# A change to a kernel

A Trainium2 kernel in raw Bass. Each change is traced through the code before it is run; then its result is given, and at the end why.

## The inputs

From the reference program:

~~~python
D_MODEL = 1024
BATCH = 1
SEQ = 512
DEPTH = 4
DEC_BATCH = 1
DEC_SEQ = 32
PAST_LEN = 256
CHUNK = 64
EPS = 1e-6
NEG_INF = -1e30
MIXER_PATTERN = ('gla', 'band_attn', 'rglru')
GLA_HEADS = 4
GLA_DK = D_MODEL // 2 // GLA_HEADS
GLA_DV = D_MODEL // GLA_HEADS
GLA_GATE_RANK = 16
GLA_GATE_TAU = 16.0
GLA_IN = 2 * GLA_HEADS * GLA_DK + 2 * GLA_HEADS * GLA_DV
ATT_HEADS = 16
ATT_DH = D_MODEL // ATT_HEADS
ATT_PREV_CHUNKS = 8
ATT_BAND = ATT_PREV_CHUNKS * CHUNK
ATT_MAX_REL = 128
LRU_WIDTH = ((4 * D_MODEL // 3 + 255) // 256) * 256
LRU_BLOCKS = 16
LRU_BLOCK = LRU_WIDTH // LRU_BLOCKS
CONV_WIDTH = 4
LRU_C = 8.0
D_FF = ((8 * D_MODEL // 3 + 255) // 256) * 256
kernel_name = 'hybrid_streaming_encoder_step'
~~~

The reference program's inputs, by name, type and shape:

~~~text
x_prompt: float32 [1, 512, 1024]
x_sample: float32 [1, 32, 1024]
state_l0_gla: float32 [1, 4, 128, 256]
cache_l1_k: float32 [1, 256, 16, 64]
cache_l1_v: float32 [1, 256, 16, 64]
state_l2_h: float32 [1, 1536]
state_l2_conv: float32 [1, 3, 1536]
state_l3_gla: float32 [1, 4, 128, 256]
l0_norm_mix: float32 [1024]
l0_gla_w_in: float32 [1024, 3072]
l0_gla_w_gate_a: float32 [1024, 16]
l0_gla_w_gate_b: float32 [16, 512]
l0_gla_b_gate: float32 [512]
l0_gla_head_norm: float32 [256]
l0_gla_w_out: float32 [1024, 1024]
l0_norm_ffn: float32 [1024]
l0_ffn_w_in: float32 [1024, 5632]
l0_ffn_w_out: float32 [2816, 1024]
l1_norm_mix: float32 [1024]
l1_att_w_qkv: float32 [1024, 3072]
l1_att_rel_bias: float32 [16, 257]
l1_att_w_out: float32 [1024, 1024]
l1_norm_ffn: float32 [1024]
l1_ffn_w_in: float32 [1024, 5632]
l1_ffn_w_out: float32 [2816, 1024]
l2_norm_mix: float32 [1024]
l2_lru_w_in: float32 [1024, 3072]
l2_lru_conv_w: float32 [4, 1536]
l2_lru_conv_b: float32 [1536]
l2_lru_w_rgate: float32 [16, 96, 96]
l2_lru_b_rgate: float32 [1536]
l2_lru_w_igate: float32 [16, 96, 96]
l2_lru_b_igate: float32 [1536]
l2_lru_lambda: float32 [1536]
l2_lru_w_out: float32 [1536, 1024]
l2_norm_ffn: float32 [1024]
l2_ffn_w_in: float32 [1024, 5632]
l2_ffn_w_out: float32 [2816, 1024]
l3_norm_mix: float32 [1024]
l3_gla_w_in: float32 [1024, 3072]
l3_gla_w_gate_a: float32 [1024, 16]
l3_gla_w_gate_b: float32 [16, 512]
l3_gla_b_gate: float32 [512]
l3_gla_head_norm: float32 [256]
l3_gla_w_out: float32 [1024, 1024]
l3_norm_ffn: float32 [1024]
l3_ffn_w_in: float32 [1024, 5632]
l3_ffn_w_out: float32 [2816, 1024]
final_norm: float32 [1024]
~~~

## The kernel

This version passes the check below. Parts that the changes do not touch are left out, as marked.

~~~python
from contextlib import ExitStack
import concourse.bass as bass
from concourse import mybir
F32 = mybir.dt.float32
F32R = mybir.dt.float32r
U32 = mybir.dt.uint32
ALU = mybir.AluOpType
ACT = mybir.ActivationFunctionType
AX = mybir.AxisListType
ds = bass.ds
P = 128
D_MODEL, SEQ, DEC_SEQ, PAST = 1024, 512, 32, 256
TOK = SEQ + DEC_SEQ
HALF = TOK // 2
XT = D_MODEL // P
# ... lines 16 to 21 stand in the diff
VT = GLA_DV // P
ATT_HEADS, ATT_DH, MAX_REL = 16, 64, 128
PAIRS = ATT_HEADS // 2
# ... lines 25 to 28 left out
ALL, SAMPLE = slice(0, P), slice(P - DEC_SEQ, P)
PAIR_STEPS = 3 * XT
WARM_UP = 23
SUM_AT, SPREAD_AT = 6, 2
# ... lines 33 to 58 left out
KMAX = 12
VEC_A = [("l0_norm_mix", XT), ("l0_norm_ffn", XT), ("l1_norm_mix", XT), ("l1_norm_ffn", XT),
# ... lines 61 to 63 left out
VEC_B = [("l2_lru_conv_b", LT), ("l2_lru_b_rgate", LT), ("l2_lru_b_igate", LT), ("l2_lru_lambda", LT),
         ("state_l2_h", LT), ("l2_lru_conv_w", CONV_W * LT)]
VEC_C = [("state_l2_conv", CPAD * LT)]
def columns(vectors):
    at, out = 0, {}
# ... lines 69 to 72 left out
COL_A, ROWS_A = columns(VEC_A)
COL_B, ROWS_B = columns(VEC_B)
COL_C, ROWS_C = columns(VEC_C)
# ... lines 76 to 79 left out
    at, base = 0, {}
# ... lines 81 to 86 left out
def encoder_step(nc, d, o, layers=4):
    base, total_blocks = schedule(layers)
    stat_of, n_stat = {}, 0
# ... lines 90 to 98 left out
    with ctx:
        def sb(name, shape, dt=F32, c=ctx):
            return c.enter_context(nc.sbuf_tensor(name, shape, dt))
        def sem(name):
            return ctx.enter_context(nc.semaphore(name))
        x = sb("x", [P, XT, TOK])
        xg_hi = sb("xg_hi", [P, XT, TOK], F32R)
        xg_lo = sb("xg_lo", [P, XT, TOK], F32R)
        raw = [sb(f"raw{s}", [P, KMAX, P]) for s in range(2)]
        w_hi = [sb(f"w_hi{s}", [P, KMAX, P], F32R) for s in range(2)]
        w_lo = [sb(f"w_lo{s}", [P, KMAX, P], F32R) for s in range(2)]
        ident = sb("ident", [P, P])
        mean_x = sb("mean_x", [P, 1])
        mean_h = sb("mean_h", [P, P])
        eps = sb("eps", [P, 1])
        vec_a = sb("vec_a", [P, ROWS_A])
        vec_b = sb("vec_b", [P, ROWS_B])
        vec_c = sb("vec_c", [P, ROWS_C])
# ... lines 117 to 121 left out
        rstd = sb("rstd", [P, TOK])
# ... lines 123 to 131 left out
        def make_start(a):
            return dict(x_rows=a("x_rows", [P, QT + 1, D_MODEL]), vec_rows=a("vec_rows", [P, 3, P]),
# ... lines 134 to 137 left out
            return dict(h_hi=a("h_hi", [P, FH, TOK], F32R), h_lo=a("h_lo", [P, FH, TOK], F32R),
                        g=a("ffn_g", [P, TOK]), sg=a("ffn_sg", [P, TOK]), u=a("ffn_u", [P, TOK]))
        def make_gla(a):
# ... lines 141 to 151 stand in the diff
                     y_hi=a("gla_y_hi", [P, XT, TOK], F32R))
            with ExitStack() as c:
                b["on"] = sb("gla_on", [P, XT, TOK], F32, c)
            b["y_lo"] = a("gla_y_lo", [P, XT, TOK], F32R)
            return b
        def make_att(a):
            b = {n: [a(f"att_{n}{c}", [P, TOK]) for c in range(2)] for n in ("q", "k", "v")}
            b.update(y_hi=a("att_y_hi", [P, XT, TOK], F32R), y_lo=a("att_y_lo", [P, XT, TOK], F32R),
# ... lines 160 to 181 left out
        ST, FF, GL, AT, LR, EN = (with_region(m) for m in
                                  (make_start, make_ffn, make_gla, make_att, make_lru, make_end))
        slot = [ctx.enter_context(nc.psum_tensor(f"slot{s}", [P, 2, 512], F32)) for s in range(2)]
        aux = [ctx.enter_context(nc.psum_tensor(f"aux{i}", [P, 2, 512], F32)) for i in range(2)]
        A0, A1, A2, A3 = (aux[i // 2][:, i % 2, :] for i in range(4))
        def halves(ap):
            return ap.rearrange("p (a n) -> p a n", a=2)
        def one(t, m, cols=slice(0, TOK), rows=slice(0, P)):
            return t[rows, ds(m, 1), cols].rearrange("p a n -> p (a n)")
        bias_dram = nc.dram_tensor("bias_scratch", (ATT_HEADS, BT_ROW), F32).ap()
        s_vec, s_rel, s_bs = sem("vec_rows_in"), sem("rel_in"), sem("bias_stored")
        s_xr, s_g0 = [sem(f"x_rows_in{t}") for t in range(QT + 1)], sem("first_gain_in")
        s_wz, s_xs, s_x0a, s_rsq = sem("warm_zero"), sem("x_sample"), sem("x_start_act"), sem("row_squares")
        s_cd, s_cp, s_row = sem("const_vector"), sem("const_pool"), sem("bias_rows")
        s_vt, s_vc = sem("vectors_turned"), sem("vectors_ready")
        s_raw = [sem(f"raw_in{s}") for s in range(2)]
        s_hi, s_lo, s_mm, s_free = sem("w_hi"), sem("w_lo"), sem("block_done"), sem("block_read")
        s_xt, s_x0, s_xhi, s_xlo = sem("x_turned"), sem("x_start"), sem("xg_hi"), sem("xg_lo")
        s_xsq, s_xad, s_sq = sem("x_square"), sem("square_added"), sem("squares_summed")
        s_st1, s_rms, s_inv, s_st2, s_rstd = (sem(n) for n in ("mean_mm", "rms", "inv_rms", "inv_spread", "inv_ready"))
        s_sg, s_h, s_hhi, s_hlo = sem("ffn_silu"), sem("ffn_h"), sem("h_hi"), sem("h_lo")
        s_wb, s_gm, s_z, s_abs, s_exp, s_ln, s_mn, s_g, s_b, s_e, s_df, s_ekd = (sem("gla_" + n) for n in (
            "gate_b_in", "gate_mm", "z", "abs", "exp", "ln", "min", "g", "cumsum", "exps", "diff", "exp_kd"))
        s_qe, s_ke, s_kd, s_vtm, s_vte, s_kdm, s_kde, s_atm, s_ate, s_um, s_s, s_om, s_oe, s_sil = (sem("gla_" + n) for n in (
# ... lines 206 to 211 stand in the diff
        s_kc = [sem(f"att_cache_in{c}") for c in range(2)]
        s_btm, s_tm, s_te, s_kvo, s_sm, s_sc, s_p, s_iv, s_pn, s_ptm, s_pte, s_pvm, s_ahi, s_alo = (
            sem("att_" + n) for n in ("bias_masked", "turned", "turned_read", "kv_out", "score_mm",
                                      "score", "prob", "inv_sum", "prob_normed", "prob_turned", "prob_read",
                                      "pv_mm", "y_hi", "y_lo"))
        s_last, s_lastx = sem("att_last_pair_mm"), sem("att_last_pair_added")
        s_pad, s_gw0, s_gin, s_gelu, s_cst, s_c0, s_tap, s_tail, s_gmm, s_gsg, s_th, s_ta, s_w, s_sqr, s_ix, s_u, s_scan, s_htail = (
            sem("lru_" + n) for n in ("pad", "gate_zero", "gate_in", "gelu", "conv_state", "conv0", "taps", "x_tail",
                                      "gate_mm", "sigmoid", "tanh", "exps", "w", "sqrt", "ix", "u", "scan", "h_tail"))
        s_lyv, s_lyhi, s_lylo, s_tlm, s_tlr, s_tlo, s_le, s_l = (sem("lru_" + n) for n in (
            "y", "y_hi", "y_lo", "tail_turned", "tail_rows", "tail_out", "lam_exp", "lam"))
        s_xf, s_ym, s_ye, s_yd, s_ya, s_yo, s_lab = (sem(n) for n in (
            "end_x_gain", "end_turned", "end_rows", "end_scaled_dve", "end_scaled_act", "y_out", "lam_abs"))
        s_go, s_lst, s_p0, s_tri, s_hp = (sem(n) for n in ("go_ones", "lam_steps", "pool_consts", "tri", "head_square"))
# ... lines 226 to 255 left out
        def norm_no(i, name):
            if name == "mix_out":
                return stat_of[i, "ffn"]
            return stat_of[i + 1, "mix"] if i < last else stat_of["final"]
        def next_k(i, name):
            n = ORDER.index(name) + 1
# ... lines 262 to 264 left out
                return None
            return "low" if MIXERS[i + 1] == "gla" else XT
# ... lines 267 to 273 stand in the diff
            sp.dma_start(ST["x_rows"][SAMPLE, QT, :], d["x_sample"][0]).then_inc(s_xr[QT], 16)
            for t in range(QT):
                sp.dma_start(ST["x_rows"][:, t, :], d["x_prompt"][0, t * P:(t + 1) * P, :]).then_inc(s_xr[t], 16)
            def load_vectors():
                for v, vectors in enumerate((VEC_A, VEC_B, VEC_C)):
                    at = 0
                    for name, rows in vectors:
                        src = d[name]
                        form = {1: "(c p) -> c p", 2: "b (c p) -> (b c) p", 3: "a b (c p) -> (a b c) p"}[len(src.shape)]
                        sp.dma_start(ST["vec_rows"][at:at + rows, v, :], src.rearrange(form, p=P)).then_inc(s_vec, 16)
                        at += rows
            def load(b, par, src, kt):
                if not (isinstance(b, int) and b < 2):
                    sp.wait_ge(s_lo, b - 1)
                sp.dma_start(raw[par][:, 0:kt, :], src).then_inc(s_raw[par], 16)
# ... lines 289 to 303 left out
            for i in range(layers):
                pre, kind = f"l{i}_", MIXERS[i]
                b0 = base[i, "mix_in"]
                if kind == "gla":
                    gl = gla_no[i]
                    w, p0 = w3(pre + "gla_w_in"), b0 % 2
                    if b0:
                        sp.wait_ge(s_lo, b0 - 1)
# ... lines 312 to 317 left out
                    def store_states(h):
                        sp.wait_ge(s_s, (h + (4 * gl + 1)) * (NCHUNK + 1))
                        for n, src in zip((2, 3) if gl == 0 else (12, 13), (GL["s"][:, NCHUNK - 1, :], GL["s_out"][:, :])):
                            sp.dma_start(o[n][0, h, :, :], src).then_inc(s_sout, 16)
# ... lines 322 to 337 left out
                elif kind == "att":
# ... lines 339 to 348 left out
                    def store_kv(j):
                        sp.wait_ge(s_te, 3 * j + 3)
                        for n, src in ((4, AT["k_t"]), (5, AT["v_t"])):
                            dst = o[n].rearrange("a (t p) h e -> (a p) t (h e)", p=P)
                            sp.dma_start(dst[:, :, j * P:(j + 1) * P], src[:, 0:QT, :]).then_inc(s_kvo, 16)
                            dst = o[n + 2].rearrange("a t h e -> (a t) (h e)")
# ... lines 355 to 395 left out
                if kind == "lru":
                    sp.wait_ge(s_tlr, 1)
                    for n, r0, r1 in ((9, 0, 3), (11, 3, 6), (8, 6, 7), (10, 7, 8)):
                        dst = (o[n][0] if r1 <= 6 else o[n]).rearrange("c (n p) -> (c n) p", p=P)
                        sp.dma_start(dst, LR["tail_rows"][r0 * LT:r1 * LT, :]).then_inc(s_tlo, 16)
# ... lines 401 to 421 left out
        def _(act):
            act.dma_start(ST["gain_rows"][P - DEC_SEQ:P - DEC_SEQ + XT, :], d["l0_norm_mix"].rearrange("(c p) -> c p", p=P)).then_inc(s_g0, 16)
            act.dma_start(raw[0][:, 0, :].rearrange("p (k n) -> p k n", k=XT), w3("l0_gla_w_gate_a")).then_inc(s_raw[0], 16)
            def split(b, par, kt):
                if kt is None:
                    return
                act.wait_ge(s_raw[par], (b - par) * 8 + 16)
# ... lines 429 to 436 stand in the diff
                act.activation(one(xg_hi, m), one(x, m), ACT.Copy, scale=gain(norm, m)).then_inc(s_xhi, 1)
            def x_square(k, m, par, first=False):
# ... lines 439 to 449 left out
                act.activation(sq_x[par][:, :], one(x, m), ACT.Square).then_inc(s_xsq, 1)
            def stat(k):
                act.wait_ge(s_st1, k)
                act.activation(rms5[:, :], A2[:, 480:481 + QT], ACT.Sqrt, bias=eps[:, 0:1]).then_inc(s_rms, 1)
            act.wait_ge(s_cd, 1)
            for n, t in enumerate((QT, *range(QT))):
                rows = SAMPLE if t == QT else ALL
                act.wait_ge(s_xr[t], 16)
# ... lines 458 to 463 stand in the diff
                act.activation(x[:, m, 0:SEQ], X_BANKS[m], ACT.Copy).then_inc(s_x0a, 1)
            def x_part(m):
                if m in X_BY_ACT:
                    act.wait_ge(s_x0a, X_BY_ACT.index(m) + 1)
                else:
                    act.wait_ge(s_x0, len([n for n in range(m) if n not in X_BY_ACT]) + 1)
# ... lines 470 to 472 left out
            x_copy(3)
            x_part(2)
# ... lines 475 to 489 stand in the diff
                act.activation(lam_t[0][:, :], lam_t[0][:, :], ACT.Exp, scale=-1.0).then_inc(s_le, 1)
            def gla(i, b0):
# ... lines 492 to 515 left out
                def kd_rows(h):
# ... lines 517 to 519 left out
                    act.activation(GL["kd_t"][:, 0:QT, :], A3[:, :].rearrange("p (t n) -> p t n", n=P),
                                   ACT.Copy).then_inc(s_kde, 1)
# ... lines 522 to 549 left out
                def silu(m):
                    act.wait_ge(s_free, b0 + R0 + m + 1)
                    act.activation(GL["r"][:, m % 2, :], GL["r"][:, m % 2, :], ACT.Silu).then_inc(s_sil, 1)
                def y_split(m):
                    act.wait_ge(s_yv, gl * XT + m + 1)
                    act.activation(GL["y_hi"][:, m, :], GL["yv"][:, :], ACT.Copy).then_inc(s_yhi, 1)
                def head_step(h, n):
# ... lines 557 to 562 left out
                    if n in (38, 40):
                        v_rows(h, (38, 40).index(n))
                    if n in (58, 62):
                        o_read(h, (58, 62).index(n))
                    if n == 67:
                        head_rms(h)
                if b0:
# ... lines 570 to 575 stand in the diff
                        split(b0 + b + 1, (b0 + b + 1) % 2, XT)
                    if k == 2 and b > R0:
                        silu(b - 1 - R0)
# ... lines 579 to 584 left out
            def attention(i, b0):
# ... lines 586 to 594 left out
                def rows_out(j, n):
# ... lines 596 to 599 left out
                    if n < 2:
                        dst = AT["k_t"] if n == 0 else AT["v_t"]
# ... lines 602 to 676 left out
            def lru(i, b0):
# ... lines 678 to 689 left out
                def sigmoid(g, m):
                    t, dst = m // 2, (LR["r"], LR["i"])[m % 2]
# ... lines 692 to 796 left out
            for i in range(layers):
# ... lines 798 to 800 left out
                for hf in range(2):
                    b0, q0 = base[i, f"up{hf}"], (2 * i + hf) * FH
                    def up(t, first, nxt):
# ... lines 804 to 806 left out
                        act.wait_ge(s_free, b0 + t * 2 + 1)
# ... lines 808 to 810 left out
                        act.activation(one(FF["h_hi"], t), FF["u"][:, :], ACT.Copy).then_inc(s_hhi, 1)
# ... lines 812 to 821 left out
            act.wait_ge(s_inv, stat_of["final"] + 1)
            act.wait_ge(s_ye, XT)
            for h, cols in enumerate(END_HALVES):
                act.activation(EN["rows"][:, 3, cols], EN["rows"][:, 3, cols], ACT.Copy, scale=inv5[:, 3:4]).then_inc(s_ya, 1)
# ... lines 826 to 828 left out
        def _(dve):
            dve.memset(w_lo[0][:, 0, :].bitcast(F32), 0.0)
            dve.memset(w_lo[1][:, 0:4, :].bitcast(F32), 0.0).then_inc(s_wz, 1)
            dve.memset(mean_x[:, :], 1.0 / D_MODEL)
# ... lines 833 to 838 left out
            def split(b, par, kt):
                if kt is None:
# ... lines 841 to 849 stand in the diff
            def last_square(k):
                dve.wait_ge(s_xsq, XT * k)
                dve.wait_ge(s_xad, (XT - 2) * k)
                dve.tensor_tensor(sq_sum[:, :], sq_sum[:, :], sq_x[(XT - 1) % 2][:, :], ALU.add).then_inc(s_sq, 1)
            def xg_split(m, norm, u):
                dve.wait_ge(s_xhi, u + 1)
                dve.scalar_tensor_tensor(one(xg_lo, m), one(x, m), gain(norm, m), one(xg_hi, m).bitcast(F32),
                                         ALU.mult, ALU.subtract).then_inc(s_xlo, 1)
            def read(b, par, dst, rows=P):
                dve.wait_ge(s_mm, b + 1)
# ... lines 860 to 867 stand in the diff
                dve.wait_ge(s_rstd, k + 1)
            dve.wait_ge(s_xt, 1)
            dve.tensor_copy(x[:, :, SEQ:TOK], A3[:, 0:XT * DEC_SEQ].rearrange("p (m n) -> p m n", n=DEC_SEQ)).then_inc(s_xs, 1)
            dve.tensor_copy(vec_a[:, 0:XT], A3[:, XT * DEC_SEQ:XT * DEC_SEQ + XT]).then_inc(s_vc, 1)
            def x_copy(m):
                dve.wait_ge(s_xt, m + 2)
                dve.tensor_copy(x[:, m, 0:SEQ], X_BANKS[m]).then_inc(s_x0, 1)
            def x_rest(m):
                xg_split(m, "l0_norm_mix", m)
            x_copy(0)
            x_copy(1)
            split(0, 0, "low")
            x_rest(0)
            x_copy(2)
# ... lines 882 to 898 stand in the diff
                done = 0
                def step(ins):
# ... lines 901 to 924 left out
                dve.tensor_tensor(lru_c8[:, :], low[:, :], tmp[:, :], ALU.add).then_inc(s_l, 1)
                dve.wait_ge(s_l, 1)
                dve.tensor_scalar(lru_c16[:, :], lru_c8[:, :], 2.0, None, ALU.mult).then_inc(s_l, 1)
            def gla(i, b0):
                gl = gla_no[i]
                bg, hn = COL_A[f"l{i}_gla_b_gate"], COL_A[f"l{i}_gla_head_norm"]
                def take(n):
                    b = b0 + n
                    if n < R0:
# ... lines 934 to 941 left out
                        dst = (GL["q"][:, :], GL["k"][:, :], GL["v"][:, 0, :], GL["v"][:, 1, :])[j]
                    else:
                        dst = GL["r"][:, (n - R0) % 2, :]
# ... lines 945 to 988 left out
                def state(h, c):
# ... lines 990 to 992 left out
                    if c == NCHUNK:
                        dve.wait_ge(s_sin, q * 16 + 16)
                        dve.wait_ge(s_sout, q * 32)
# ... lines 996 to 1010 left out
                    dve.scalar_tensor_tensor(GL["on"][:, 2 * h + j, :], GL["o"][:, j, :], vec_a[:, hn + j:hn + j + 1],
                                             GL["inv"][:, :], ALU.mult, ALU.mult).then_inc(s_on, 1)
# ... lines 1013 to 1016 left out
                def y_rest(m):
                    dve.wait_ge(s_yhi, gl * XT + m + 1)
                    dve.tensor_tensor(GL["y_lo"][:, m, :], GL["yv"][:, :], GL["y_hi"][:, m, :].bitcast(F32),
                                      ALU.subtract).then_inc(s_ylo, 1)
                def head_step(h, n):
# ... lines 1022 to 1036 left out
                    if n == 69:
                        head_inv(h)
                    if n in (70, 71):
# ... lines 1040 to 1051 stand in the diff
                        take(b - 1)
                    if k == 2:
                        split(b0 + b + 1, (b0 + b + 1) % 2, XT)
# ... lines 1055 to 1063 left out
            def attention(i, b0):
                def take(n):
                    b, (j, part) = b0 + n, (n // 3, n % 3)
                    dst = AT[("q", "k", "v")[part]][j % 2]
# ... lines 1068 to 1072 left out
                    else:
                        dve.wait_ge(s_mm, b + 1)
                        dve.scalar_tensor_tensor(halves(dst[:, ::-1]), slot[b % 2][:, :, 0:HALF], -ATT_DH ** -0.5,
                                                 halves(rstd[:, :]), ALU.mult, ALU.mult).then_inc(s_free, 1)
# ... lines 1077 to 1287 left out
            for i in range(layers):
# ... lines 1289 to 1291 left out
                for hf in range(2):
                    b0, q0 = base[i, f"up{hf}"], (2 * i + hf) * FH
                    def up(t, first, nxt):
# ... lines 1295 to 1305 left out
                        dve.tensor_tensor(one(FF["h_lo"], t), FF["u"][:, :], one(FF["h_hi"], t).bitcast(F32),
                                          ALU.subtract).then_inc(s_hlo, 1)
# ... lines 1308 to 1315 left out
            dve.wait_ge(s_rms, stat_of["final"] + 1)
            dve.reciprocal(inv5[:, :], rms5[:, :]).then_inc(s_inv, 1)
            dve.wait_ge(s_inv, stat_of["final"] + 1)
# ... lines 1319 to 1321 left out
                    dve.tensor_scalar(EN["rows"][:, t, cols], EN["rows"][:, t, cols], inv5[:, t:t + 1], None,
                                      ALU.mult).then_inc(s_yd, 1)
        @block.tensor
        def _(pe):
            def turn(out, in_, at=0):
                rows = slice(at, at + in_.shape[0])
                return pe.transpose(out, in_, ident[rows, rows])
            pe.wait_ge(s_wz, 1)
# ... lines 1330 to 1338 left out
            turn(A3[:, XT * DEC_SEQ:XT * DEC_SEQ + XT], ST["gain_rows"][P - DEC_SEQ:P - DEC_SEQ + XT, :], P - DEC_SEQ)
            pe.wait_ge(s_xr[QT], 16)
            for m in range(XT):
                ins = turn(A3[:, m * DEC_SEQ:(m + 1) * DEC_SEQ], ST["x_rows"][SAMPLE, QT, m * P:(m + 1) * P], P - DEC_SEQ)
            ins.then_inc(s_xt, 1)
            for t in range(QT):
                pe.wait_ge(s_xr[t], 16)
                for m in range(XT):
                    if t == 0 and m == XT - 1:
                        pe.wait_ge(s_vc, 1)
                    ins = turn(X_BANKS[m][:, t * P:(t + 1) * P], ST["x_rows"][:, t, m * P:(m + 1) * P])
# ... lines 1350 to 1360 stand in the diff
                        ins = pe.matmul(slot[par][:, hf, 0:HALF], w[par][:, k, :], a[:, k, hf * HALF:(hf + 1) * HALF],
                                        start=(k == 0 and at == 0), stop=(k == kt - 1 and at == 2))
                return ins
# ... lines 1364 to 1370 stand in the diff
            def mm_block(b, par, kt, hi, lo, ready=None, hooks={}, between=None, low=False):
                pe.wait_ge(s_lo, b + 1)
                if not (isinstance(b, int) and b < 2):
                    pe.wait_ge(s_free, b - 1)
                for k in range(kt):
                    if k in hooks:
                        hooks[k]()
                    if ready:
                        pe.wait_ge(ready[0], ready[1](k))
                    ins = low_step(par, k) if low else k_step(par, k, kt, hi, lo)
                    if k == kt - 1:
                        ins.then_inc(s_mm, 1)
                    if between:
                        between(k)
            def stat_sum(k, mean):
                pe.wait_ge(s_sq, k)
                for t in range(QT + 1):
                    cols = slice(t * P, (t + 1) * P) if t < QT else slice(TOK - P, TOK)
                    ins = pe.matmul(A2[:, 480 + t:481 + t], sq_sum[:, cols], mean[:, 0:1], start=True, stop=True)
# ... lines 1390 to 1416 stand in the diff
                    wb = GL["wb"][:, h * P:(h + 1) * P]
                    pe.matmul(A2[:, 0:HALF], wb, GL["low"][:, 0:HALF], start=True, stop=True)
                    pe.matmul(A3[:, 0:HALF], wb, GL["low"][:, HALF:TOK], start=True, stop=True).then_inc(s_gm, 1)
                def turn_kd(h):
# ... lines 1421 to 1423 left out
                    for t in range(QT):
                        ins = turn(A3[:, t * P:(t + 1) * P], GL["kd"][:, t * P:(t + 1) * P])
# ... lines 1426 to 1439 left out
                def turn_v(h, j):
                    q = h + 4 * gl
                    pe.wait_ge(s_free, b0 + 4 * h + 4 + j)
                    pe.wait_ge(s_hrt, q)
                    for t in range(QT):
                        ins = turn((A0, A1)[j][:, t * P:(t + 1) * P], GL["v"][:, j, t * P:(t + 1) * P])
                    if j:
                        pe.wait_ge(s_kde, q + 1)
                        turn(A3[0:DEC_SEQ, 0:P], GL["v"][:, 0, SEQ:TOK])
                        turn(A3[0:DEC_SEQ, P:2 * P], GL["v"][:, 1, SEQ:TOK])
                        ins = turn(A3[0:DEC_SEQ, 2 * P:3 * P], GL["kd"][:, SEQ:TOK])
                    ins.then_inc(s_vtm, 1)
                def outer(h, c):
                    q = h + 4 * gl
                    rows = slice(c % 2 * CHUNK, c % 2 * CHUNK + (CHUNK if c < NCHUNK else DEC_SEQ))
                    if c == NCHUNK:
                        pe.wait_ge(s_vte, 2 * q + 2)
                    if c == 1:
                        pe.wait_ge(s_ate, 2 * q + 2)
                        if h < GLA_HEADS - 1:
                            pe.wait_ge(s_z, q + 2)
                    if 3 <= c < NCHUNK:
                        pe.wait_ge(s_s, q * (NCHUNK + 1) + (c - 2 if c < 7 else 7))
                    pe.matmul(OUTER_BANK[c][:, 0:GLA_DV], GL["kd_t"][rows, c // 2, :], GL["v_t"][rows, c // 2, :],
                              start=True, stop=True).then_inc(s_um, 1)
                def out(h, j, t):
                    q, bank, vj = h + 4 * gl, (A0, A1)[j], slice(j * P, (j + 1) * P)
                    qe = GL["qe"][h % 2]
                    if j == 0:
                        pe.wait_ge(s_s, q * (NCHUNK + 1) + max(5, 2 * t + 2))
                    elif t == 0:
                        pe.wait_ge(s_s, (q + 1) * (NCHUNK + 1))
                        for n in range(VT):
                            cols, vn = slice(n * DEC_SEQ, (n + 1) * DEC_SEQ), slice(n * P, (n + 1) * P)
                            pe.matmul(A2[:, cols], GL["v_t"][0:DEC_SEQ, QT, vn], GL["at_s"][:, :], start=True, stop=False)
                            pe.matmul(A2[:, cols], s_in[:, vn], qe[:, SEQ:TOK], start=False, stop=True)
                    ins = pe.matmul(bank[:, t * P:(t + 1) * P], GL["v_t"][:, t, vj], GL["at"][:, t, :], start=True, stop=False)
                    for c in (2 * t, 2 * t + 1):
                        if c:
                            cols = slice(c * CHUNK, (c + 1) * CHUNK)
                            ins = pe.matmul(bank[:, cols], GL["s"][:, c - 1, vj], qe[:, cols], start=False, stop=bool(c % 2))
                    if t == QT - 1:
                        ins.then_inc(s_om, 1)
                def mean_sq(h):
                    pe.wait_ge(s_hp, h + 4 * gl + 1)
                    pe.matmul(A0[:, :], mean_h[:, :], GL["sq0"][:, 0:SEQ], start=True, stop=True)
                    pe.matmul(A1[:, 0:DEC_SEQ], mean_h[:, :], GL["sq0"][:, SEQ:TOK], start=True, stop=True).then_inc(s_hst, 1)
# ... lines 1487 to 1512 stand in the diff
                            head_step(h, n)
                    return step
                for b in range(2, GLA_BLOCKS):
                    mm_block(b0 + b, (b0 + b) % 2, XT, xg_hi, xg_lo, between=steps(b))
                return GL["y_hi"], GL["y_lo"], (s_ylo, lambda n: gl * XT + n + 1)
            def attention(i, b0):
                def scores(j, t):
                    z, (q, k) = j * ITEMS + t, (AT["q"][j % 2], AT["k"][j % 2])
                    if t == 0:
                        pe.wait_ge(s_free, b0 + 3 * j + 3)
# ... lines 1523 to 1714 left out
        def _(pool):
            pool.memset(ident[:, :], 0.0).then_inc(s_p0, 1)
            pool.memset(ST["tri_f"][:, :], 1.0).then_inc(s_p0, 1)
            pool.memset(ST["bias_rows"][:, :], -1.0).then_inc(s_p0, 1)
# ... lines 1719 to 1721 left out
            pool.affine_select(ST["tri_f"][:, :], ST["tri_f"][:, :], pattern=[[1, P]], compare_op=ALU.is_ge, fill=0.0, base=0,
                               channel_multiplier=-1).then_inc(s_p0, 1)
            pool.wait_ge(s_p0, 4)
            pool.memset(ST["tri_f"][0:CHUNK, CHUNK:P], 0.0).then_inc(s_p0, 1)
            pool.wait_ge(s_p0, 5)
            pool.tensor_copy(tri[:, :], ST["tri_f"][:, :]).then_inc(s_tri, 1)
            flat = SEQ - 1 - MAX_REL
            pool.dma_start(ST["rel_rev"][:, :], d["rel_rev"][:, 0:REL - 1]).then_inc(s_rel, 16)
            pool.wait_ge(s_rel, 16)
            pool.tensor_scalar(ST["bias_rows"][:, 0:flat], ST["bias_rows"][:, 0:flat], ST["rel_rev"][:, 0:1], None, ALU.mult)
            pool.tensor_scalar(ST["bias_rows"][:, flat:flat + REL - 1], ST["rel_rev"][:, :], -1.0, None,
# ... lines 1733 to 1738 stand in the diff
                    pool.wait_ge(s_xsq, m + (XT * (k - 1) + 1))
                    if m > 1:
                        pool.wait_ge(s_xad, m + ((XT - 2) * (k - 1) - 1))
                    pool.tensor_tensor(sq_sum[:, :], sq_sum[:, :], sq_x[par][:, :], ALU.add).then_inc(s_xad, 1)
# ... lines 1743 to 1745 left out
                            pool.wait_ge(ready, count)
                    add(m, m % 2)
# ... lines 1748 to 1755 stand in the diff
                    pool.wait_ge(s_e, q + 1)
                    pool.wait_ge(s_atm, q)
# ... lines 1758 to 1762 left out
                def squares(h):
                    q = h + 4 * gl
                    pool.wait_ge(s_oe, 2 * q + 2)
                    pool.tensor_tensor(GL["sq0"][:, :], GL["sq0"][:, :], GL["sq1"][:, :], ALU.add).then_inc(s_hp, 1)
                for h in range(GLA_HEADS):
                    keys(h)
# ... lines 1769 to 1775 stand in the diff
                    pool.wait_ge(s_bt[j % 2], (j // 2 + 1) * 16)
                    pool.memset(AT["bias"][j % 2][CHUNK:P, :, SEQ - CHUNK:SEQ], -NEG_INF).then_inc(s_btm, 1)
                return ((s_kvo, 64 * PAIRS),)
            def lru(i, b0):
                conv_state = vec_c[:, :].rearrange("p (r c) -> p r c", c=LT)
                pool.wait_ge(s_mm, b0 + 1)
                pool.memset(LR["gate_w"][:, :, :, :], 0.0).then_inc(s_gw0, 1)
                def state_in(n):
# ... lines 1784 to 1786 left out
                    pool.tensor_copy(LR["xp"][n % 2][:, CS:CS + CPAD].unsqueeze(2), conv_state[:, :, n:n + 1]).then_inc(s_cst, 1)
                def tail_x(n):
                    xp = LR["xp"][n % 2]
                    pool.wait_ge(s_free, b0 + lru_x(n) + 1)
# ... lines 1791 to 1841 left out
~~~

## The check

Each version is built for the chip and then run in the instruction-level simulator with its race detector on. The run must end, and the outputs must be finite and agree with the reference within bounds. A version can fail by a data race, a semaphore race, a deadlock, NaN or inf, wrong values, a read of memory that it has not written, or a refusal by the build. The simulator fills memory that was never written with NaN and refuses most reads of bytes that still belong to an earlier tile.

## Change 1, to the kernel above

~~~diff
--- before.py
+++ after.py
@@ -16,6 +16,7 @@
 EPS = 1e-6
 NEG_INF = -1e30
 GLA_HEADS, GLA_DK, GLA_DV, GATE_RANK, GATE_TAU = 4, 128, 256, 16, 16.0
+GATE_ROWS = 6 * GATE_RANK
 CHUNK = 64
 NCHUNK = SEQ // CHUNK
 QT = SEQ // P
@@ -141,11 +142,12 @@
             b = {n: a("gla_" + n, [P, TOK]) for n in
                  ("q", "k", "z", "mn", "ez", "b", "eb", "enb", "ekd", "ke", "kd", "inv", "sq0", "sq1")}
             b["yv"] = b["q"]
+            b["wb_in"], b["low_in"] = b["sq0"][0:GATE_ROWS, 0:GLA_HEADS * GLA_DK], b["sq1"][0:GATE_ROWS, :]
             b["qe"] = [a(f"gla_qe{c}", [P, TOK]) for c in range(2)]
             b["dec"] = [a(f"gla_dec{c}", [P, NCHUNK + 1]) for c in range(2)]
             for n in ("v", "r", "o"):
                 b[n] = a("gla_" + n, [P, VT, TOK])
-            b.update(low=a("gla_low", [2 * GATE_RANK, TOK]), wb=a("gla_wb", [2 * GATE_RANK, GLA_HEADS * GLA_DK]),
+            b.update(low=a("gla_low", [GATE_ROWS, TOK], F32R), wb=a("gla_wb", [GATE_ROWS, GLA_HEADS * GLA_DK], F32R),
                      v_t=a("gla_v_t", [P, QT + 1, GLA_DV]), kd_t=a("gla_kd_t", [P, QT + 1, P]),
                      at=a("gla_at", [P, QT, P]), at_s=a("gla_at_s", [DEC_SEQ, DEC_SEQ]),
                      s=a("gla_s", [P, NCHUNK, GLA_DV]), s_out=a("gla_s_out", [P, GLA_DV]),
@@ -206,6 +208,7 @@
             "qe", "ke", "kd", "v_turned", "v_rows", "kd_turned", "kd_rows", "scores", "masked", "outer", "state",
             "o_mm", "o_read", "silu"))
         s_asm = sem("gla_sample_scores")
+        s_wbh, s_wbl, s_lwh, s_lwl = (sem("gla_" + n) for n in ("gate_b_hi", "gate_b_lo", "low_hi", "low_lo"))
         s_at0, s_sin, s_sout, s_hst, s_hrt, s_hn, s_on, s_yv, s_yhi, s_ylo = (sem("gla_" + n) for n in (
             "at_zero", "state_in", "state_out", "head_mean", "head_rms", "head_inv", "o_normed", "y", "y_hi", "y_lo"))
         s_bt = [sem(f"att_bias_in{c}") for c in range(2)]
@@ -267,7 +270,13 @@
         def split_tiles(i, name):
             return XT * (1 + 2 * i + (name == "down1"))
         X_BANKS = [slot[m // 2][:, m % 2, :] for m in range(4)] + [A0, A1, A2, A3]
-        X_BY_ACT = (3, 5, 7)
+        X_BY_ACT = (3, 5, 6, 7)
+        def low_part(par, n):
+            at = w_hi[par][:, 0:XT, 0:GATE_ROWS].rearrange("p k (c n) -> p k c n", n=2 * GATE_RANK)
+            return at[:, :, :, n * GATE_RANK:(n + 1) * GATE_RANK]
+        def low_raw(par):
+            at = raw[par][:, 0, :].rearrange("p (k n) -> p k n", k=XT).unsqueeze(2)
+            return at.broadcast_to([P, XT, 3, GATE_RANK])
         block = ctx.enter_context(nc.Block())
         @block.sync
         def _(sp):
@@ -429,8 +438,7 @@
                 if not (isinstance(b, int) and b < 2):
                     act.wait_ge(s_mm, b - 1)
                 if kt == "low":
-                    act.activation(w_hi[par][:, 0:XT, 0:GATE_RANK], raw[par][:, 0, :].rearrange("p (k n) -> p k n", k=XT),
-                                   ACT.Copy).then_inc(s_hi, 1)
+                    act.activation(low_part(par, 0), low_raw(par), ACT.Copy).then_inc(s_hi, 1)
                 else:
                     act.activation(w_hi[par][:, 0:kt, :], raw[par][:, 0:kt, :], ACT.Copy).then_inc(s_hi, 1)
             def xg_split(m, norm):
@@ -458,6 +466,7 @@
                 act.activation(ST["squares"][rows, t, :], ST["x_rows"][rows, t, :], ACT.Square,
                                accum_out=row_sq[rows, t:t + 1]).then_inc(s_rsq, 1)
             split(0, 0, "low")
+            split(1, 1, XT)
             act.wait_ge(s_vc, 1)
             def x_copy(m):
                 act.wait_ge(s_xt, m + 2)
@@ -475,15 +484,15 @@
             x_part(3)
             x_copy(5)
             x_part(4)
-            split(1, 1, XT)
+            x_copy(6)
             x_part(5)
             x_copy(7)
             x_part(6)
             x_part(7)
             act.wait_ge(s_rsq, QT + 1)
             act.activation(rms5[:, :], row_sq[:, :], ACT.Sqrt, bias=eps[:, 0:1], scale=1.0 / D_MODEL).then_inc(s_rms, 1)
-            act.wait_ge(s_vc, 4)
             def decay_abs():
+                act.wait_ge(s_vc, 4)
                 lam = vec_b[:, COL_B["l2_lru_lambda"]:COL_B["l2_lru_lambda"] + LT]
                 act.activation(lam_t[0][:, :], lam, ACT.Abs).then_inc(s_lab, 1)
                 act.wait_ge(s_lab, 1)
@@ -570,6 +579,10 @@
                     split(b0 + 1, (b0 + 1) % 2, XT)
                     stat(stat_of[i, "mix"])
                 split(b0 + 2, b0 % 2, XT)
+                act.wait_ge(s_wb, 96 * (gl + 1))
+                act.activation(GL["wb"][:, :], GL["wb_in"], ACT.Copy).then_inc(s_wbh, 1)
+                act.wait_ge(s_free, b0 + 1)
+                act.activation(GL["low"][:, :], GL["low_in"], ACT.Copy).then_inc(s_lwh, 1)
                 for n in range(XT, XT * (GLA_BLOCKS - 1)):
                     b, k = n // XT + 1, n % XT
                     if k == 1:
@@ -841,9 +854,8 @@
                     return
                 dve.wait_ge(s_hi, b + 1)
                 if kt == "low":
-                    dve.tensor_tensor(w_hi[par][:, 0:XT, GATE_RANK:2 * GATE_RANK],
-                                      raw[par][:, 0, :].rearrange("p (k n) -> p k n", k=XT),
-                                      w_hi[par][:, 0:XT, 0:GATE_RANK].bitcast(F32), ALU.subtract).then_inc(s_lo, 1)
+                    dve.tensor_tensor(low_part(par, 1), low_raw(par), low_part(par, 0).bitcast(F32),
+                                      ALU.subtract).then_inc(s_lo, 1)
                 else:
                     dve.tensor_tensor(w_lo[par][:, 0:kt, :], raw[par][:, 0:kt, :], w_hi[par][:, 0:kt, :].bitcast(F32),
                                       ALU.subtract).then_inc(s_lo, 1)
@@ -860,8 +872,12 @@
                 dve.tensor_tensor(halves(dst), slot[par][0:rows, :, 0:HALF], halves(rstd[0:rows, :]),
                                   ALU.mult).then_inc(s_free, 1)
             def stat(k, dst):
+                stat_inv(k)
+                stat_take(k, dst)
+            def stat_inv(k):
                 dve.wait_ge(s_rms, k + 1)
                 dve.reciprocal(inv5[:, :], rms5[:, :]).then_inc(s_inv, 1)
+            def stat_take(k, dst):
                 dve.wait_ge(s_st2, k + 1)
                 dve.tensor_copy(dst[:, 0:SEQ], A3[:, :])
                 dve.tensor_copy(dst[:, SEQ:TOK], A2[:, 0:DEC_SEQ]).then_inc(s_rstd, 1)
@@ -882,17 +898,13 @@
             x_rest(1)
             x_rest(2)
             x_copy(4)
-            x_rest(3)
-            x_rest(4)
-            x_copy(6)
-            split(1, 1, XT)
-            x_rest(5)
-            x_rest(6)
-            x_rest(7)
-            dve.wait_ge(s_vt, 3)
-            dve.tensor_copy(vec_a[:, XT:ROWS_A], A3[:, XT:ROWS_A]).then_inc(s_vc, 1)
-            for v, (dst, rows) in enumerate(((vec_b, ROWS_B), (vec_c, ROWS_C)), 1):
-                dve.tensor_copy(dst[:, :], A3[:, v * P:v * P + rows]).then_inc(s_vc, 1)
+            for m in range(3, XT):
+                x_rest(m)
+            def take_vectors():
+                dve.wait_ge(s_vt, 3)
+                dve.tensor_copy(vec_a[:, XT:ROWS_A], A0[:, XT:ROWS_A]).then_inc(s_vc, 1)
+                for v, (dst, rows) in enumerate(((vec_b, ROWS_B), (vec_c, ROWS_C)), 1):
+                    dve.tensor_copy(dst[:, :], A0[:, v * P:v * P + rows]).then_inc(s_vc, 1)
             def decays_of_lru():
                 e, z, z2, poly, tmp, low = lam_t
                 lam = vec_b[:, COL_B["l2_lru_lambda"]:COL_B["l2_lru_lambda"] + LT]
@@ -1040,12 +1052,25 @@
                         o_norm(h, n - 70)
                 if b0:
                     split(b0 + 1, (b0 + 1) % 2, XT)
-                stat(stat_of[i, "mix"], rstd)
+                    stat(stat_of[i, "mix"], rstd)
+                    read(b0, b0 % 2, GL["low_in"], GATE_ROWS)
+                    split(b0 + 2, b0 % 2, XT)
+                else:
+                    stat_inv(0)
+                    split(2, 0, XT)
+                    stat_take(0, rstd)
+                    read(0, 0, GL["low_in"], GATE_ROWS)
+                    take_vectors()
+                mid, end = slice(2 * GATE_RANK, 4 * GATE_RANK), slice(4 * GATE_RANK, GATE_ROWS)
+                dve.wait_ge(s_wbh, gl + 1)
+                dve.tensor_tensor(GL["wb"][end, :], GL["wb_in"][end, :], GL["wb"][end, :].bitcast(F32),
+                                  ALU.subtract).then_inc(s_wbl, 1)
+                dve.wait_ge(s_lwh, gl + 1)
+                dve.tensor_tensor(GL["low"][mid, :], GL["low_in"][mid, :], GL["low"][mid, :].bitcast(F32),
+                                  ALU.subtract).then_inc(s_lwl, 1)
                 dve.wait_ge(s_bs, 16)
                 dve.memset(GL["at"][:, :, :], 0.0)
                 dve.memset(GL["at_s"][:, :], 0.0).then_inc(s_at0, 1)
-                read(b0, b0 % 2, GL["low"][:, :], 2 * GATE_RANK)
-                split(b0 + 2, b0 % 2, XT)
                 for n in range(XT, XT * (GLA_BLOCKS - 1)):
                     b, k = n // XT + 1, n % XT
                     if k == 0:
@@ -1350,11 +1375,9 @@
                     if t == QT - 1:
                         ins.then_inc(s_xt, 1)
             def turn_vectors():
-                pe.wait_ge(s_x0a, 3)
                 pe.wait_ge(s_vec, 16 * (len(VEC_A) + len(VEC_B) + len(VEC_C)))
                 for v, rows in enumerate((ROWS_A, ROWS_B, ROWS_C)):
-                    turn(A3[:, v * P:v * P + rows], ST["vec_rows"][0:rows, v, :]).then_inc(s_vt, 1)
-            pe.wait_ge(s_x0, 2)
+                    turn(A0[:, v * P:v * P + rows], ST["vec_rows"][0:rows, v, :]).then_inc(s_vt, 1)
             def k_step(par, k, kt, hi, lo):
                 for w, a, at in ((w_hi, hi, 0), (w_hi, lo, 1), (w_lo, hi, 2)):
                     for hf in range(2):
@@ -1364,7 +1387,7 @@
             def low_step(par, k):
                 for a in (xg_hi, xg_lo):
                     for hf in range(2):
-                        ins = pe.matmul(slot[par][0:2 * GATE_RANK, hf, 0:HALF], w_hi[par][:, k, 0:2 * GATE_RANK],
+                        ins = pe.matmul(slot[par][0:GATE_ROWS, hf, 0:HALF], w_hi[par][:, k, 0:GATE_ROWS],
                                         a[:, k, hf * HALF:(hf + 1) * HALF], start=(k == 0 and a is xg_hi),
                                         stop=(k == XT - 1 and a is xg_lo))
                 return ins
@@ -1390,27 +1413,41 @@
                 ins.then_inc(s_st1, 1)
             def stat_spread(k):
                 pe.wait_ge(s_inv, k + 1)
-                if k == 0:
-                    pe.wait_ge(s_vc, 4)
                 for t in range(QT):
                     turn(A3[:, t * P:(t + 1) * P], inv5[:, t:t + 1].broadcast_to([P, P]))
                 turn(A2[:, 0:DEC_SEQ], inv5[SAMPLE, QT:QT + 1].broadcast_to([DEC_SEQ, P]), P - DEC_SEQ).then_inc(s_st2, 1)
             def first_two(i, b0, k, seen, low=False):
                 p0 = b0 % 2
-                hooks = {SUM_AT: lambda: stat_sum(k, mean_x)} if k else {}
+                hooks = {SUM_AT: lambda: stat_sum(k, mean_x)}
                 mm_block(b0, p0, XT, xg_hi, xg_lo, ready=(s_xlo, lambda n: seen + n + 1), hooks=hooks, low=low)
-                if k == 0:
-                    turn_vectors()
-                    pe.wait_ge(s_x0, 3)
                 mm_block(b0 + 1, 1 - p0, XT, xg_hi, xg_lo, hooks={SPREAD_AT: lambda: stat_spread(k)})
+            def first_pair(b0):
+                pe.wait_ge(s_lo, 1)
+                pe.wait_ge(s_x0, 2)
+                for k in range(XT):
+                    pe.wait_ge(s_xlo, k + 1)
+                    ins = low_step(b0 % 2, k)
+                    if k == XT - 1:
+                        ins.then_inc(s_mm, 1)
+                        pe.wait_ge(s_x0a, len(X_BY_ACT))
+                        stat_spread(0)
+                    if k == 0:
+                        pe.wait_ge(s_lo, 2)
+                        pe.wait_ge(s_x0, 3)
+                        pe.wait_ge(s_x0a, 1)
+                    if k < XT - 1:
+                        k_step((b0 + 1) % 2, k, XT, xg_hi, xg_lo)
+                k_step((b0 + 1) % 2, XT - 1, XT, xg_hi, xg_lo).then_inc(s_mm, 1)
+                turn_vectors()
             def gla(i, b0):
                 gl = gla_no[i]
                 def gate(h):
                     q = h + 4 * gl
                     if h == 0:
-                        pe.wait_ge(s_wb, 32 * (gl + 1))
-                        pe.wait_ge(s_free, b0 + 1)
-                        pe.wait_ge(s_rstd, stat_of[i, "mix"] + 1)
+                        if i == 0:
+                            pe.wait_ge(s_vc, 4)
+                        pe.wait_ge(s_wbl, gl + 1)
+                        pe.wait_ge(s_lwl, gl + 1)
                     else:
                         pe.wait_ge(s_ate, 2 * q)
                         pe.wait_ge(s_vte, 2 * q)
@@ -1487,26 +1524,30 @@
                 def head_step(h, n):
                     if n == 9:
                         gate(h)
-                    if n == 33:
+                    if n == 34:
                         turn_kd(h)
-                    if n == 34:
                         scores(h)
-                    if n == 36:
+                    if n == 37:
                         scores_sample(h)
-                    if n in (37, 39):
-                        turn_v(h, (37, 39).index(n))
-                    if n == 45:
+                        turn_v(h, 0)
+                    if n == 39:
+                        turn_v(h, 1)
+                    if n == 46:
                         outer(h, NCHUNK)
-                    if n in (46, 48, 50):
-                        outer(h, n - 46)
-                        outer(h, n - 45)
-                    if n in (52, 53):
-                        outer(h, n - 46)
-                    if 54 <= n < 54 + VT * QT:
-                        out(h, (n - 54) // QT, (n - 54) % QT)
+                    if n in (46, 48, 50, 53):
+                        c = 2 * (46, 48, 50, 53).index(n)
+                        outer(h, c)
+                        outer(h, c + 1)
+                    if n in (55, 57, 59, 61):
+                        m = 2 * (55, 57, 59, 61).index(n)
+                        for at in (m, m + 1):
+                            out(h, at // QT, at % QT)
                     if n == 66:
                         mean_sq(h)
-                first_two(i, b0, stat_of[i, "mix"], XT * 2 * i, low=True)
+                if i == 0:
+                    first_pair(b0)
+                else:
+                    first_two(i, b0, stat_of[i, "mix"], XT * 2 * i, low=True)
                 def steps(b):
                     def step(k):
                         for h, n in heads_at((b - 1) * XT + k):
@@ -1733,6 +1774,10 @@
                                ALU.mult).then_inc(s_row, 1)
             pool.wait_ge(s_row, 1)
             pool.dma_start(bias_dram, ST["bias_rows"][:, :]).then_inc(s_bs, 16)
+            pool.wait_ge(s_hi, 2)
+            pool.wait_ge(s_xt, 1)
+            pool.tensor_tensor(w_lo[1][:, 0:XT, :], raw[1][:, 0:XT, :], w_hi[1][:, 0:XT, :].bitcast(F32),
+                               ALU.subtract).then_inc(s_lo, 1)
             pool.wait_ge(s_bs, 16)
             def x_norm_sum(k, stored=()):
                 def add(m, par):
@@ -1748,8 +1793,8 @@
             def gla(i, b0):
                 gl = gla_no[i]
                 pool.wait_ge(s_mm, b0 + 1)
-                for n in range(2):
-                    pool.dma_start(GL["wb"][n * GATE_RANK:(n + 1) * GATE_RANK, :], d[f"l{i}_gla_w_gate_b"]).then_inc(s_wb, 16)
+                for n in range(6):
+                    pool.dma_start(GL["wb_in"][n * GATE_RANK:(n + 1) * GATE_RANK, :], d[f"l{i}_gla_w_gate_b"]).then_inc(s_wb, 16)
                 def keys(h):
                     q = h + 4 * gl
                     pool.wait_ge(s_free, b0 + 4 * h + 3)
@@ -1769,7 +1814,7 @@
                     if h:
                         squares(h - 1)
                 squares(GLA_HEADS - 1)
-                return ((s_wb, 32 * (gl + 1)), (s_sout, 32 * GLA_HEADS * (gl + 1)))
+                return ((s_wb, 96 * (gl + 1)), (s_sout, 32 * GLA_HEADS * (gl + 1)))
             def attention(i, b0):
                 pool.wait_ge(s_sq, stat_of[i, "mix"])
                 for j in range(PAIRS):
~~~

### Trace

1. Hunks in order.
- `GATE_ROWS` = 96.
- `wb_in` and `low_in` are views of `gla_sq0` and `gla_sq1`. `low` and `wb` become 96-row F32R.
- Four semaphores are added: `s_wbh`, `s_wbl`, `s_lwh`, `s_lwl`.
- `X_BY_ACT` becomes (3,5,6,7). `low_part` and `low_raw` are views of `w_hi[par]` and `raw[par]`.
- ACT: the low split writes three copies, `split(1, 1, XT)` moves ahead of the x copies, `x_copy(6)` moves here, the `s_vc` 4 wait moves into `decay_abs`, and roundings of `wb` and `low` are added.
- DVE: the low split takes the new views, `stat` is cut in two, `split(1,1,XT)` and `x_copy(6)` are gone, vectors are read from A0, and residuals of `wb` and `low` are added.
- PE: `turn_vectors` writes A0, `low_step` has 96 rows, `first_pair` interleaves blocks 0 and 1, the gate waits change, and the head steps are regrouped.
- Pool: block 1's low split with `.then_inc(s_lo, 1)`, six `wb_in` DMAs, and 96 per layer on `s_wb`.

2. Shapes of the low path. `w_hi[par][:, 0:XT, 0:96]` is viewed as [128, 8, 3, 32], and part n takes 16 columns of each 32. The source is [128, 8, 3, 16] by broadcast, so the shapes agree. `low_step` writes 96 partitions and 272 fp32 columns per half, 1088 bytes, inside one bank. Nothing is wrong here.

3. Gate arithmetic. Rows 0:32, 32:64 and 64:96 each hold the products with the hi and lo weights. `wb` holds the same 16 rows six times. ACT rounds all 96 rows. DVE replaces `low[32:64]` by its residual and `wb[64:96]` by its residual. The sum over 96 rows is r(low)·r(wb) + residual(low)·r(wb) + r(low)·residual(wb), which is a sound three-term product. The slices start at partitions 32 and 64, with both inputs of each instruction in the same quadrant. `s_wb` is 6·16 = 96 per layer and matches both waits.

4. PSUM banks in `first_pair`. Block 0 uses slot 0, which is `X_BANKS[0]` and `[1]`; `pe.wait_ge(s_x0, 2)` covers DVE copies 0 and 1. Block 1 uses slot 1, banks 2 and 3: `s_x0` 3 covers copy 2, and `s_x0a` 1 covers ACT copy 3. `stat_spread(0)` writes A3 and A2, which held x tiles 7 and 6; `s_x0a` 4 covers copies 3, 5, 6 and 7. `turn_vectors` writes A0, tile 4. The PE has by then waited `s_xlo` 8, and `x_rest(4)` needs `s_xhi` 5, which needs ACT's `x_part(4)` after `s_x0` 4. That closes A0.

5. Could the interleaving deadlock? The PE at k = 7 increments `s_mm` to 1, then waits `s_x0a` 4 and `s_inv` 1. ACT reaches `x_copy(7)` and the Sqrt without needing the PE's result. DVE runs `stat_inv(0)` after `s_rms` 1, then `split(2, 0, XT)` on `s_hi` 3, which ACT gives after `s_mm` 1. `stat_take` waits `s_st2` 1, given by `stat_spread(0)`. `take_vectors` waits `s_vt` 3, given after block 1. ACT waits `s_wb` 96, and Pool issues those DMAs after `s_mm` 1. ACT waits `s_free` 1 from DVE's `read(0, ...)`. The printed lines form no cycle.

6. Vectors. `s_vc` gets 1 from the first gains and 3 from `take_vectors`, 4 in all. The gate waits `s_vc` 4 before head 0, and `decay_abs` waits the same. The first later A0 writer for head 0, `turn_v`, follows that gate on the PE queue.

7. Pool's new instruction. It reads `raw[1]` and `w_hi[1]` after `s_hi` 2, and ACT's `split(1, 1, XT)` waited for `raw[1]`. It writes `w_lo[1]`, which the warm-up reads; `s_xt` 1 comes from a later transpose on the in-order PE. All operands are in SBUF. Data for block 1 is therefore covered.

8. What else does that instruction signal? It increments `s_lo`. In the old code both `split(0, 0, "low")` and `split(1, 1, XT)` sat on DVE, so 1 meant block 0 and 2 meant both. Now DVE gives the increment for block 0 and Pool the one for block 1. Pool's waits before it are `s_row` 1, `s_hi` 2 and `s_xt` 1. DVE's `split(0, 0, "low")` stands after `x_copy(0)` and `x_copy(1)`, which wait `s_xt` 2 and 3. Does any Pool wait imply that DVE has passed `split(0)`? `s_hi` 2 comes from ACT, which runs both splits with no wait on DVE's split between them. `s_xt` 1 precedes DVE's copies. No printed line orders the two increments, in either direction.

9. Who waits for value 1? The PE has `pe.wait_ge(s_lo, 1)` at the head of `first_pair`. If Pool is first, this wait passes on block 1's increment while `low_part(0, 1)` is unwritten. The data read itself is rescued by `pe.wait_ge(s_xlo, k + 1)`, since `x_rest(0)` follows the split on DVE. The wait still can be met by either of two unordered increments.

10. The second waiter is SP. `load` for b = 2 has `sp.wait_ge(s_lo, b - 1)`, that is 1, then a DMA into `raw[0]`. DVE's `split(0)` reads `raw[0][:, 0, :]` through `low_raw(0)`. If Pool increments first, the DMA may overwrite `raw[0]` before DVE reads it. No other wait in `load` protects those bytes. The `s_lo` 2 and later waits are sound: 2 needs both, and DVE's third increment follows its own first.

11. Overlays. `low_in` and `wb_in` lie in the shared region over start buffers. DVE writes `low_in` before `dve.wait_ge(s_bs, 16)`, so an overlap with `bias_rows` would matter; the start layout is left out and cannot be settled. ACT's squares are ordered before through `s_rms`.

12. Head steps. `outer` for c = 0..7 goes at 46, 48, 50 and 53, and `out` pairs at 55 to 61, with `mean_sq` at 66. ACT reads o at 58 and 62, after j = 0 completes at 57 and j = 1 at 61. This is consistent.

13. Weighing. The counted `s_lo` with two unordered incrementers is present on every schedule as an ordering fault. The overwrite of `raw[0]` follows from it only when Pool comes first, and plausible timing puts DVE's shorter work ahead. The detector should therefore meet the ambiguous wait for `s_lo` 1 first, with a data race on `raw[0]` as the alternative report. The forecast is a semaphore race.

Verdict before the run: it fails with a semaphore race (chance of passing: 20 in 100).

### Result

The version failed with a semaphore race.

~~~text
SemaphoreRace: SP (I-80) waits for semaphore $121 w_lo >= 1, which can be met by Pool (I-19159) (incremented it to 1) and also by DVE (I-3947) (incremented it to 2): on hardware the wait may pass after either.
~~~

## Trying a fix

Steps 8 to 10 found this fault: the message's Pool (I-19159) and DVE (I-3947) are the two unordered incrementers of `w_lo`, and SP (I-80) is step 10's waiter for 1. Pool must wait for DVE's increment, which also settles step 9's PE wait.

~~~diff
--- before.py
+++ after.py
@@ -1776,4 +1776,5 @@
             pool.dma_start(bias_dram, ST["bias_rows"][:, :]).then_inc(s_bs, 16)
             pool.wait_ge(s_hi, 2)
+            pool.wait_ge(s_lo, 1)
             pool.wait_ge(s_xt, 1)
             pool.tensor_tensor(w_lo[1][:, 0:XT, :], raw[1][:, 0:XT, :], w_hi[1][:, 0:XT, :].bitcast(F32),
~~~

Pool's increment now follows DVE's, so 1 always means block 0. DVE's third follows `s_mm` 1, before which the PE has waited for `s_lo` 2. DVE reaches `split(0, 0, "low")` without needing Pool's new subtraction, so no cycle appears and no count changes. The remaining risk is a second fault, above all where `low_in` and `wb_in` overlay start buffers whose layout is left out; a pass is the likelier outcome. Chance of passing: 77 in 100.

The patched version passed the check.

The run confirms the patch as a whole on the simulator; it was not run on a chip. It cures the fault: Pool's increment comes after DVE's first. Given up is the overlap of Pool's subtraction with DVE's `x_copy(0)`, `x_copy(1)` and `split(0, 0, "low")`. The wait need not stand on Pool's own queue: `act.wait_ge(s_lo, 1)` before ACT's `split(1, 1, XT)` would give the same order through `s_hi`.

## Why change 1 failed

The deciding rule is that of counted waits: where the increments are equal, as the +1s on `s_lo` are, an increment that a wait does not count is safe only when it is ordered after the wait or after the increments counted. Before the change, DVE's own order gave that for blocks 0 and 1.

A chip could give wrong results: the printed code lets SP overwrite `raw[0]` while DVE still has to read it, giving wrong low weights. Not run on a chip.

The trace in hindsight. The forecast was right, and steps 8 and 10 decided it with the real cause. Step 13 is false in "plausible timing puts DVE's shorter work ahead": the message has Pool at 1 and DVE at 2. Step 8's list of Pool's waits leaves out the earlier `s_p0` and `s_rel`, which cover Pool's own work and do not order DVE's split. Step 10's reason for value 2, "DVE's third increment follows its own first", is too thin; PE's wait for 2, named in the try's forecast, is what closes it, through ACT's `s_hi` 3.

Step 7 leans on left-out warm-up lines, and step 11 leaves the `bias_rows` overlay open. The result settles the ordering doubt of steps 8 to 10. The patched version keeps the overlay and passed the check.

To carry over. When one of several increments of a counted semaphore moves to another engine, check for each waited value, in every waiter, that each increment which the wait does not count is ordered after the wait or after the increments that it counts, and which buffer's reuse that value guards.
